# A change to a kernel

A Trainium2 kernel in Tile for eight cores. Each change is traced through the code before it is run; then its result is given, and at the end why.

## The inputs

From the reference program:

~~~python
D_MODEL = 1024
BATCH = 1
SEQ = 512
DEPTH = 2
GRID_W = 64
CTX_LEN = 256
N_MIXERS = 3
Q_BLOCK = 128
ROPE_BASE = 10000.0
NORM_EPS = 1e-6
DIFF_DH = 64
DIFF_HEADS = D_MODEL // (2 * DIFF_DH)
GQA_DH = 128
GQA_HEADS = D_MODEL // GQA_DH
GQA_KV_HEADS = max(GQA_HEADS // 4, 1)
GQA_GROUP = GQA_HEADS // GQA_KV_HEADS
GLA_HEADS = 4
GLA_DK = D_MODEL // 2
GLA_DV = D_MODEL
GLA_DK_H = GLA_DK // GLA_HEADS
GLA_DV_H = GLA_DV // GLA_HEADS
GLA_GATE_RANK = 16
GLA_TAU = 16.0
GLA_CHUNK = 64
FFN_HIDDEN = ((8 * D_MODEL // 3 + 255) // 256) * 256
N_A = len(range(0, DEPTH, N_MIXERS))
N_B = len(range(1, DEPTH, N_MIXERS))
N_C = len(range(2, DEPTH, N_MIXERS))
kernel_name = 'hybrid_diff_gqa_gla_prefix_dit'
~~~

The reference program's inputs, by name, type and shape, before any split over the cores:

~~~text
x: bfloat16 [1, 512, 1024]
c: bfloat16 [1, 1024]
ctx: bfloat16 [1, 256, 1024]
c_ctx: bfloat16 [1024]
ada_w: bfloat16 [2, 1024, 6144]
ada_b: bfloat16 [2, 6144]
norm1_g: bfloat16 [2, 1024]
norm2_g: bfloat16 [2, 1024]
ffn_w_gu: bfloat16 [2, 1024, 5632]
ffn_w_down: bfloat16 [2, 2816, 1024]
diff_w_in: bfloat16 [1, 1024, 3072]
diff_w_out: bfloat16 [1, 1024, 1024]
diff_q_norm: bfloat16 [1, 64]
diff_k_norm: bfloat16 [1, 64]
diff_lambda_q1: bfloat16 [1, 64]
diff_lambda_k1: bfloat16 [1, 64]
diff_lambda_q2: bfloat16 [1, 64]
diff_lambda_k2: bfloat16 [1, 64]
diff_subln: bfloat16 [1, 128]
gqa_w_in: bfloat16 [1, 1024, 1536]
gqa_w_out: bfloat16 [1, 1024, 1024]
gqa_q_norm: bfloat16 [1, 128]
gqa_k_norm: bfloat16 [1, 128]
gla_w_in: bfloat16 [0, 1024, 3072]
gla_gate_w1_fwd: bfloat16 [0, 1024, 16]
gla_gate_w2_fwd: bfloat16 [0, 16, 512]
gla_gate_b_fwd: bfloat16 [0, 512]
gla_gate_w1_bwd: bfloat16 [0, 1024, 16]
gla_gate_w2_bwd: bfloat16 [0, 16, 512]
gla_gate_b_bwd: bfloat16 [0, 512]
gla_out_norm: bfloat16 [0, 256]
gla_w_out: bfloat16 [0, 1024, 1024]
~~~

## The kernel

This version passes the check below. Parts that the changes do not touch are left out, as marked.

~~~python
import math
import numpy as np
import concourse.bass as bass
from concourse import mybir
from concourse.kernels.custom_comms.mesh import tile_mesh_einops_device
BF = mybir.dt.bfloat16
FH = mybir.dt.float16
F32 = mybir.dt.float32
FR = mybir.dt.float32r
ACTF = mybir.ActivationFunctionType
OP = mybir.AluOpType
AX = mybir.AxisListType
# ... lines 13 to 15 left out
LAMBDA_INIT = 0.2
NM = 32
N = 256
HID = 352
KT = [(0, 128), (128, 128), (256, 96)]
def input_shard_spec():
    return {
        "x": (None, ALL, None),
        "ctx": (None, ALL, None),
        "c": (None, ALL),
        "c_ctx": (ALL,),
        "ada_w": (None, ALL, None),
        "ffn_w_down": (None, ALL, None),
    }
def rope_tables(dh):
    q = dh // 4
    half = dh // 2
    inv = (10000.0 ** (-np.arange(0, half, 2, dtype=np.float32) / np.float32(half))).astype(np.float32)
    tok = np.arange(512)
    tok = tok.reshape(8, 2, 32).transpose(1, 0, 2).reshape(-1)
    cos = np.zeros((128, 512), np.float32)
    sin = np.zeros((128, 512), np.float32)
    for p in range(128):
        d = p % dh
        pos = (tok // 64 if d < half else tok % 64).astype(np.float32)
        ang = pos * inv[(d % half) % q]
        cos[p] = np.cos(ang)
        sign = -1.0 if (d % half) < q else 1.0
        sin[p] = sign * np.sin(ang)
    return cos, sin
def kernel(tc, ins, outs):
    nc = tc.nc
    out = outs[0][0] if len(outs[0].shape) == 3 else outs[0]
    cos0, sin0 = rope_tables(64)
    cos1, sin1 = rope_tables(128)
    tabs = {n: nc.inline_tensor(a, name=n) for n, a in dict(cos0=cos0, sin0=sin0, cos1=cos1, sin1=sin1).items()}
    eye = np.eye(128, dtype=np.float32)
    blk = np.zeros((128, 128), np.float32)
    blk[:64, :64] = 1
    blk[64:, 64:] = 1
    perm = np.zeros((128, 128), np.float32)
    for m in range(128):
        perm[m + 32 if (m % 64) < 32 else m - 32, m] = 1.0
    c16 = nc.inline_tensor(np.concatenate([eye, blk, perm, np.ones((128, 128), np.float32)], 1).astype(np.float16), name="c16")
    cf32 = nc.inline_tensor(np.concatenate([eye, perm], 1), name="cf32")
    def collective(dst, src, pattern, stream, a2a=False):
        kw = {"rearrange" if a2a else "repeat": pattern}
        tile_mesh_einops_device(tc, dst, src, replica_groups=GROUPS, stream=stream, **kw)
    pid = nc.sync.partition_id()
    with tc.sbuf_pool(name="w", bufs=1) as wp, tc.sbuf_pool(name="act", bufs=1) as ap, \
            tc.sbuf_pool(name="tmp", bufs=2) as tp, tc.psum_pool(name="ps", bufs=1) as pp, \
            tc.manual_schedule(engines={mybir.EngineType.PE, mybir.EngineType.Activation, mybir.EngineType.DVE,
                                        mybir.EngineType.Pool, mybir.EngineType.SP}):
        mark = {"pe": None}
        def mm(*a, **k):
            mark["pe"] = nc.tensor.matmul(*a, **k)
        def bank(shape, dt=F32):
            return pp.tile(shape, dt, name="b", tag="b", bufs=4)
        def load(dst, src, gate=True):
            d = nc.sync.dma_start(out=dst, in_=src)
            if gate and mark["pe"] is not None:
                tc.add_manual_dep(d.ins, mark["pe"].ins.name,
                                  mybir.DependencyInfo(mybir.DependencyClass.Sync, mybir.DependencyReason.DATA), reason="prefetch")
        cvec = ap.tile([128, 2], BF, name="cvec")
        with nc.allow_non_contiguous_dma(reason="two short vectors"):
            nc.sync.dma_start(out=cvec[:, 0:1], in_=ins["c"][:, :].rearrange("o p -> p o"))
            nc.scalar.dma_start(out=cvec[:, 1:2], in_=ins["c_ctx"][:].rearrange("(p o) -> p o", o=1))
        adaA = wp.tile([128, 2048], BF, name="adaA")
        adaB = wp.tile([128, 4096], BF, name="adaB", tag="wd1")
        adaC = wp.tile([128, 6144], BF, name="adaC", tag="gu1")
        nc.sync.dma_start(out=adaA[:], in_=ins["ada_w"][0, :, 0:2048])
        xin = ap.tile([96, 1024], BF, name="xin", tag="mine")
        nc.sync.dma_start(out=xin[0:32, :], in_=ins["ctx"][0])
        nc.sync.dma_start(out=xin[32:96, :], in_=ins["x"][0])
        cst = wp.tile([128, 512], FH, name="cst")
        nc.scalar.dma_start(out=cst[:], in_=c16[:, :])
        ident, blk16, perm16, one16 = (cst[:, i * 128:(i + 1) * 128] for i in range(4))
        vec = wp.tile([128, 128], BF, name="vec")
        nc.vector.memset(vec[:], 0.0)
        vecb = wp.tile([128, 128], BF, name="vecb")
# ... lines 96 to 101 stand in the diff
                return adaC[:, c * 128:(c + 1) * 128]
            return adaA[:, c * 128:(c + 1) * 128] if c < 16 else adaB[:, c * 128 - 2048:c * 128 - 1920]
        w0 = wp.tile([128, 8, 3, 128], BF, name="w0", tag="w0")
        def load_w0(j):
# ... lines 106 to 111 stand in the diff
        nc.vector.reciprocal(ce[:], ce[:])
        cs = ap.tile([128, 2], F32, name="cs")
        nc.vector.tensor_tensor(out=cs[:], in0=ce[:], in1=cvec[:], op=OP.mult)
        ch = ap.tile([128, 4], FH, name="ch")
        nc.vector.tensor_copy(ch[:, 0:2], cs[:])
        nc.vector.tensor_tensor(out=ch[:, 2:4], in0=cs[:], in1=ch[:, 0:2], op=OP.subtract)
        modT = wp.tile([128, 2, 48, 2], F32, name="modT")
        vT = wp.tile([128, 128], F32, name="vT")
        bT = wp.tile([128, 96], F32, name="bT")
        def mod_send(name, pieces):
            n = sum(c1 - c0 for _, c0, c1 in pieces)
            ps = bank([128, 96, 4])
            mine = ap.tile([128, n, 2], F32, name=f"mm{name}")
            every = ap.tile([128, 8, n, 2], F32, name=f"me{name}", tag="ys", bufs=2)
            i = 0
            for l, c0, c1 in pieces:
                for c in range(c0, c1):
                    mm(ps[:, i, :], lhsT=ada(l, c), rhs=ch[:], start=True, stop=True)
                    i += 1
            lo = ap.tile([128, n, 2], F32, name=f"ml{name}")
            nc.vector.tensor_copy(lo[:], ps[:, 0:n, 2:4])
            nc.vector.tensor_tensor(out=mine[:], in0=ps[:, 0:n, 0:2], in1=lo[:], op=OP.add)
            collective(every[:].rearrange("p r a b -> p r (a b)"), mine[:].rearrange("p a b -> p (a b)"), "R p f -> S p R f", "mod")
            return every
        def mod_recv_pool(pieces, every):
            for k in (4, 2, 1):
                nc.gpsimd.tensor_tensor(out=every[:, 0:k], in0=every[:, 0:k], in1=every[:, k:2 * k], op=OP.add)
            i = 0
            for l, c0, c1 in pieces:
                m = c1 - c0
                nc.gpsimd.tensor_tensor(out=modT[:, l, c0:c1, :], in0=every[:, 0, i:i + m, :],
                                        in1=bT[:, l * 48 + c0:l * 48 + c1].unsqueeze(2).to_broadcast([128, m, 2]), op=OP.add)
                i += m
        def mod_recv(name, pieces, every):
            i = 0
            for l, c0, c1 in pieces:
                m = c1 - c0
                red = ap.tile([128, m, 2], F32, name=f"mr{name}{l}")
                nc.vector.reduce_sum(red[:], every[:, :, i:i + m, :].rearrange("p r a b -> p a b r"), axis=AX.X)
                nc.vector.tensor_tensor(out=modT[:, l, c0:c1, :], in0=red[:],
                                        in1=bT[:, l * 48 + c0:l * 48 + c1].unsqueeze(2).to_broadcast([128, m, 2]), op=OP.add)
                i += m
# ... lines 154 to 159 stand in the diff
        pa = [(0, 0, 16)]
# ... lines 161 to 172 stand in the diff
            load(tab[n][:], tabs[n][:, :])
        lamv = ap.tile([128, 4, 64], BF, name="lamv")
        for j, n in enumerate(["diff_lambda_q1", "diff_lambda_k1", "diff_lambda_q2", "diff_lambda_k2"]):
            load(lamv[:, j, :], ins[n][:, :].to_broadcast([128, 64]))
        cf = wp.tile([128, 256], F32, name="cf")
        load(cf[:], cf32[:, :])
        identb = wp.tile([128, 128], BF, name="identb")
        nc.vector.tensor_copy(identb[:], ident)
        oneb = wp.tile([128, 128], BF, name="oneb")
        nc.vector.memset(oneb[:], 1.0)
        epsc = wp.tile([128, 1], F32, name="epsc")
        nc.vector.memset(epsc[:], EPS)
        xT = [ap.tile([128, 8, NM], F32, name=f"xT{c}") for c in range(3)]
        psx = bank([128, 8, 96], BF)
        for t in range(8):
            nc.tensor.transpose(psx[:, t, :], xin[:, t * 128:(t + 1) * 128], identb[0:96, 0:96])
        for c in range(3):
            (nc.vector.tensor_copy if c else nc.scalar.copy)(xT[c][:], psx[:, :, c * NM:(c + 1) * NM])
        sqs, hs, halls = {}, {}, {}
        def square(c):
            sqs[c] = tp.tile([128, 8, NM], BF, name="sq", tag="sq", bufs=3)
            nc.scalar.activation(sqs[c][:], xT[c][:], ACTF.Square)
        def norm_stats(c):
            ps = bank([128, NM])
            for t in range(8):
                mm(ps[:], lhsT=oneb[:], rhs=sqs[c][:, t, :], start=t == 0, stop=t == 7)
            rs = tp.tile([128, NM], F32, name="rs", tag="rs", bufs=3)
            nc.scalar.activation(rs[:], ps[:], ACTF.Ln, scale=1.0 / 1024, bias=epsc[:])
            nc.scalar.activation(rs[:], rs[:], ACTF.Exp, scale=-0.5)
            return rs
        def norm_gain(c, G):
            k = 1 if c == 0 else 0
            xn = tp.tile([128, 8, NM], F32, name="xn", tag="xn", bufs=3)
            nc.vector.tensor_tensor(out=xn[:], in0=xT[c][:], in1=G[:, :, k:k + 1].to_broadcast([128, 8, NM]), op=OP.mult)
# ... lines 207 to 213 stand in the diff
            collective(hall[:], h[:], "R p t f -> S p t R f", c)
            halls[c] = hall[:].rearrange("p t r f -> p t (r f)")
# ... lines 216 to 221 stand in the diff
        psv = bank([128, 128], BF)
        nc.tensor.transpose(psv[0:128, 0:32], vec[0:32, :], identb[0:32, 0:32])
        nc.vector.tensor_copy(vT[:, 0:32], psv[:, 0:32])
        vecp = wp.tile([128, 128], BF, name="vecp")
        for h in range(2):
            nc.gpsimd.tensor_copy(vecp[32:64, :].rearrange("p (a b f) -> p a b f", b=2, f=16)[:, :, h, :],
                                  vec[32:64, :].rearrange("p (a b f) -> p a b f", b=2, f=16)[:, :, 1 - h, :])
        psg = bank([128, 2, 32], BF)
        nc.tensor.transpose(psg[:, 0, :], vec[32:64, :], identb[32:64, 32:64])
        nc.tensor.transpose(psg[:, 1, :], vecp[32:64, :], identb[32:64, 32:64])
        gq = wp.tile([128, 4], F32, name="gq")
        gr = wp.tile([128, 4], F32, name="gr")
        nc.scalar.activation(gq[:, 0:1], psg[:, 0, 0:1], ACTF.Copy, scale=0.125)
        nc.scalar.copy(gq[:, 1:2], psg[:, 0, 1:2])
        nc.scalar.activation(gr[:, 0:1], psg[:, 1, 0:1], ACTF.Copy, scale=0.125)
        nc.scalar.copy(gr[:, 1:2], psg[:, 1, 1:2])
        nc.scalar.activation(gq[:, 2:3], psg[:, 0, 3:4], ACTF.Copy, scale=128 ** -0.5)
        nc.scalar.copy(gq[:, 3:4], psg[:, 0, 4:5])
        sg0 = wp.tile([128, 1], F32, name="sg0")
        nc.scalar.activation(sg0[:], psg[:, 0, 2:3], ACTF.Copy, scale=1.0 - LAMBDA_INIT)
        ropes = {}
        def build_rope(l):
            cg = wp.tile([128, 2, 2, N], F32, name=f"rcos{l}", tag="rcos")
            sg = wp.tile([128, 2, 2, N], F32, name=f"rsin{l}", tag="rsin")
            for dst, n, g in ((cg, "cos", gq), (sg, "sin", gr)):
                for j in range(2):
                    src = tab[f"{n}{l}"][:].rearrange("p (a f) -> p a f", a=2)
                    sc = g[:, 2 * l + j:2 * l + j + 1]
                    if l:
                        nc.gpsimd.tensor_scalar_mul(dst[:, :, j, :], src, sc)
                    else:
                        nc.scalar.activation(dst[:, :, j, :], src, ACTF.Copy, scale=sc)
            ropes[l] = (cg, sg)
# ... lines 255 to 261 stand in the diff
        ls = ap.tile([128, 2], F32, name="ls")
        nc.vector.reduce_sum(ls[:], lp[:], axis=AX.X)
        le = ap.tile([128, 2], F32, name="le")
        nc.scalar.activation(le[:], ls[:], ACTF.Exp)
        nlam = ap.tile([128, 1], F32, name="nlam")
        nc.vector.tensor_tensor(out=nlam[:], in0=le[:, 1:2], in1=le[:, 0:1], op=OP.subtract)
        nc.vector.tensor_scalar_add(nlam[:], nlam[:], -LAMBDA_INIT)
        build_rope(0)
        wo, gu, wd = {}, {}, {}
# ... lines 271 to 351 stand in the diff
            res, ns, L = st["S", l, c, i]
            n = len(res)
            rl = tp.tile([128, 2], F32, name="rl", tag="rl", bufs=4)
            nc.vector.reciprocal(rl[:, 0:n], L[:, 0:n])
            Ds = []
            for s in range(n):
                D = tp.tile([128, 128], FH, name="D", tag="D", bufs=6)
                if s == 0:
                    nc.vector.tensor_scalar_mul(D[:], ident, rl[:, 0:1])
                else:
                    nc.vector.tensor_scalar(out=D[:], in0=ident, scalar1=rl[:, 1:2], scalar2=nlam[:], op0=OP.mult, op1=OP.mult)
                Ds.append(D)
            st["D", l, c, i] = Ds
        def T(l, c, i):
            res, ns, L = st.pop(("S", l, c, i))
            Ds = st.pop(("D", l, c, i))
            nk = ns // 128
            aT = tp.tile([128, 6, 128], FH, name="aT", tag="aT", bufs=2)
            for k0 in range(0, nk, 3):
                k1 = min(k0 + 3, nk)
                pst = bank([128, 3, 128])
                for j in range(k0, k1):
                    for s in range(len(res)):
                        mm(pst[:, j - k0, :], lhsT=res[s][:, j * 128:(j + 1) * 128], rhs=Ds[s][:], start=s == 0, stop=s == len(res) - 1)
                (nc.vector.tensor_copy if k0 == 0 else nc.scalar.copy)(aT[:, k0:k1, :], pst[:, 0:k1 - k0, :])
            st["T", l, c, i] = aT, nk
        def PV(l, c, i):
            aT, nk = st.pop(("T", l, c, i))
            if i == 0:
                st["O", c] = bank([128, N])
            psO = st["O", c]
            for j in range(nk):
                mm(psO[:, i * 128:(i + 1) * 128], lhsT=v16[l][:, j, :], rhs=aT[:, j, :], start=j == 0, stop=j == nk - 1)
        def osq(l, c):
            sq = tp.tile([128, N], BF, name="osq", tag="osq")
            nc.scalar.activation(sq[:], st["O", c][:], ACTF.Square, scale=128 ** -0.5)
            st["osq", c] = sq
        def osend(l, c):
            psO = st.pop(("O", c))
            o = ap.tile([128, N], FH, name=f"o{c}", tag=f"o{c}")
            if l == 0:
                pst = bank([128, N])
                mm(pst[:], lhsT=oneb[:], rhs=st["osq", c][:], start=True, stop=True)
                rs = tp.tile([128, N], F32, name="ors", tag="ors")
                nc.scalar.activation(rs[:], pst[:], ACTF.Ln, bias=epsc[:])
                nc.scalar.activation(rs[:], rs[:], ACTF.Exp, scale=-0.5)
                nc.vector.scalar_tensor_tensor(out=o[:], in0=psO[:], scalar=sg0[:], in1=rs[:], op0=OP.mult, op1=OP.mult)
            else:
                nc.vector.tensor_copy(o[:], psO[:])
# ... lines 401 to 411 stand in the diff
            for t in range(8):
                for hd in range(8):
                    mm(ps[:, t, :], lhsT=wo[l][:, hd, t * 128:(t + 1) * 128], rhs=g[:, hd, :], start=hd == 0, stop=hd == 7)
            residual(c, ps, l, 2)
            square(c)
        def n2(l, c):
            norm_send(c, l, norm_stats(c), norm_gain(c, G2[l]), 3)
        def n1(c):
            norm_send(c, 1, norm_stats(c), norm_gain(c, G1[1]), 0)
        def up(l, c, kt):
            if kt == 0:
                st["a", c] = ap.tile([128, 3, N], FH, name=f"a{c}", tag=f"a{c}")
            a = st["a", c]
            c0, cn = KT[kt]
            ps = bank([128, 2, N])
            for g in range(2):
                for t in range(8):
                    mm(ps[0:cn, g, :], lhsT=gu[l][:, t, g, c0:c0 + cn], rhs=halls[c][:, t, :], start=t == 0, stop=t == 7)
            sg = tp.tile([128, N], F32, name="sg", tag="sg")
            nc.scalar.activation(sg[0:cn], ps[0:cn, 0, :], ACTF.Exp, scale=-1.0)
            nc.vector.tensor_scalar(out=sg[0:cn], in0=sg[0:cn], scalar1=1e18, scalar2=1.0, op0=OP.min, op1=OP.add)
            nc.scalar.activation(sg[0:cn], sg[0:cn], ACTF.Ln)
# ... lines 434 to 603 stand in the diff
        up(1, 2, 2)
# ... lines 605 to 621 stand in the diff
~~~

## The check

Each version is built for the chip and then run in the instruction-level simulator with its race detector on. The run must end, and the outputs must be finite and agree with the reference within bounds. A version can fail by a data race, a semaphore race, a deadlock, NaN or inf, wrong values, a read of memory that it has not written, or a refusal by the build. The simulator fills memory that was never written with NaN and refuses most reads of bytes that still belong to an earlier tile. Tile gives a tile its slot at its first write; tiles of one tag take their slots in the order in which the code first writes them, while other ready work may be reordered; a deadlock over slots is found when the kernel is built. The race detector takes semaphore waits and drains, with what follows from them, as order. Queue order serves between TensorE's matmuls and transposes, except in the row-tile case below; on another engine it does not order a compute instruction's write after an earlier compute instruction's read, whatever the distance. It also counts as data races, when nothing orders them, two engines on one PSUM bank and 32-partition quadrant, reads included; two matmuls from different row tiles of one tiling mode into one bank and quadrant; and two Pool instructions in which different Q7 cores both read or both write the same 16 partitions, the cores being counted from each operand's start partition. A wait on an engine's compute instruction covers its earlier compute instructions. Most reads of SBUF or PSUM bytes last written under another tensor's name are refused, padding included.

## Change 1, to the kernel above

~~~diff
--- before.py
+++ after.py
@@ -96,6 +96,7 @@
         nc.vector.memset(vecb[:], 0.0)
         nc.scalar.dma_start(out=vecb[0:96, :], in_=ins["ada_b"][:, :].rearrange("l (c f) -> (l c) f", f=128))
         nc.scalar.dma_start(out=vec[0:16, :], in_=ins["norm1_g"][:, :].rearrange("l (c f) -> (l c) f", f=128))
+        nc.scalar.dma_start(out=vec[16:32, :], in_=ins["norm2_g"][:, :].rearrange("l (c f) -> (l c) f", f=128))
         nc.scalar.preload_act_table_set("natural_log_exp_and_others")
         def ada(l, c):
             if l:
@@ -106,6 +107,11 @@
             load(w0[:, :, j, :], ins["diff_w_in"][0, :, bass.ds(pid * 128 + 1024 * j, 128)].rearrange("(k p) c -> p k c", p=128))
         load_w0(0)
         load_w0(1)
+        for j, n in enumerate(["diff_q_norm", "diff_k_norm"]):
+            for s in range(2):
+                nc.sync.dma_start(out=vec[32 + j:33 + j, 64 * s:64 * s + 64], in_=ins[n][:, :])
+        for j, n in enumerate(["diff_subln", "gqa_q_norm", "gqa_k_norm"]):
+            nc.sync.dma_start(out=vec[34 + j:35 + j, :], in_=ins[n][:, :])
         ce = ap.tile([128, 2], F32, name="ce")
         nc.scalar.activation(ce[:], cvec[:], ACTF.Exp, scale=-1.0)
         nc.vector.tensor_scalar_add(ce[:], ce[:], 1.0)
@@ -154,6 +160,10 @@
         G1 = [wp.tile([128, 8, 2], F32, name=f"G1{l}") for l in range(2)]
         G2 = [wp.tile([128, 8, 2], F32, name=f"G2{l}") for l in range(2)]
         def gain(dst, l, seg, row, e=nc.vector):
+            if e is nc.vector:
+                e.scalar_tensor_tensor(out=dst[:], in0=modT[:, l, seg * 8:seg * 8 + 8, :], scalar=1.0,
+                                       in1=vT[:, row:row + 8].unsqueeze(2).to_broadcast([128, 8, 2]), op0=OP.add, op1=OP.mult)
+                return
             e.tensor_scalar_add(dst[:], modT[:, l, seg * 8:seg * 8 + 8, :], 1.0)
             e.tensor_tensor(out=dst[:], in0=dst[:],
                                     in1=vT[:, row:row + 8].unsqueeze(2).to_broadcast([128, 8, 2]), op=OP.mult)
@@ -161,12 +171,6 @@
         pb = [(0, 16, 48), (1, 0, 48)]
         ea = mod_send("a", pa)
         load_w0(2)
-        nc.sync.dma_start(out=vec[16:32, :], in_=ins["norm2_g"][:, :].rearrange("l (c f) -> (l c) f", f=128))
-        for j, n in enumerate(["diff_q_norm", "diff_k_norm"]):
-            for s in range(2):
-                nc.sync.dma_start(out=vec[32 + j:33 + j, 64 * s:64 * s + 64], in_=ins[n][:, :])
-        for j, n in enumerate(["diff_subln", "gqa_q_norm", "gqa_k_norm"]):
-            nc.sync.dma_start(out=vec[34 + j:35 + j, :], in_=ins[n][:, :])
         tab = {}
         for n in ("cos0", "sin0"):
             tab[n] = tp.tile([128, 512], F32, name=n, tag="qn" if n == "cos0" else "rot")
@@ -207,7 +211,8 @@
             return xn
         def norm_send(c, l, rs, xn, seg):
             k = 1 if c == 0 else 0
-            nc.vector.tensor_tensor(out=xn[:], in0=xn[:], in1=rs[:].unsqueeze(1).to_broadcast([128, 8, NM]), op=OP.mult)
+            by = rs[:, :, k:k + 1] if len(rs.shape) == 3 else rs[:].unsqueeze(1)
+            nc.vector.tensor_tensor(out=xn[:], in0=xn[:], in1=by.to_broadcast([128, 8, NM]), op=OP.mult)
             h = ap.tile([128, 8, NM], FH, name=f"h{c}", tag=f"h{c}", bufs=2)
             nc.vector.tensor_tensor(out=h[:], in0=xn[:], in1=modT[:, l, seg * 8:seg * 8 + 8, k:k + 1].to_broadcast([128, 8, NM]), op=OP.add)
             hall = ap.tile([128, 8, 8, NM], FH, name=f"hall{c}", tag=f"hall{c}", bufs=2)
@@ -216,6 +221,11 @@
         for c in range(3):
             square(c)
         rss = [norm_stats(c) for c in range(3)]
+        xrs = []
+        for c in range(3):
+            xr = tp.tile([128, 8, NM], F32, name="xr", tag="xn", bufs=3)
+            nc.vector.tensor_tensor(out=xr[:], in0=xT[c][:], in1=rss[c][:].unsqueeze(1).to_broadcast([128, 8, NM]), op=OP.mult)
+            xrs.append(xr)
         psv = bank([128, 128], BF)
         nc.tensor.transpose(psv[:], vecb[:], identb[:])
         nc.vector.tensor_copy(bT[:], psv[:, 0:96])
@@ -255,7 +265,7 @@
         mod_recv("a", pa, ea)
         gain(G1[0], 0, 1, 0)
         for c in range(3):
-            norm_send(c, 0, rss[c], norm_gain(c, G1[0]), 0)
+            norm_send(c, 0, G1[0], xrs[c], 0)
         lp = ap.tile([128, 2, 64], F32, name="lp")
         lamv4 = lamv[:].rearrange("p (a b) f -> p a b f", b=2)
         nc.vector.tensor_tensor(out=lp[:], in0=lamv4[:, :, 0, :], in1=lamv4[:, :, 1, :], op=OP.mult)
@@ -271,81 +281,91 @@
         qk16 = {l: ap.tile([128, 3, 2, N], FH if l else FR, name=f"qk{l}") for l in range(2)}
         v16 = {l: ap.tile([128, 6, 128], FH, name=f"v{l}") for l in range(2)}
         st = {}
-        def qk_mm(l, c, W):
-            ps = bank([128, 2, N])
-            j0 = 1 if (l == 1 and c == 0) else 0
-            for j in range(j0, 2):
+        def qk_mm(l, c, W, js=(0, 1)):
+            if ("ps", c) not in st:
+                st["ps", c] = bank([128, 2, N])
+            ps = st["ps", c]
+            a, b = js[0], js[-1] + 1
+            for j in js:
                 for t in range(8):
                     mm(ps[:, j, :], lhsT=W[:, t, j, :], rhs=halls[c][:, t, :], start=t == 0, stop=t == 7)
+            qh = None
+            if c and l:
+                qh = tp.tile([128, 2, N], FH, name="qh", tag="qh")
+                nc.scalar.copy(qh[:, a:b], ps[:, a:b])
             sq = tp.tile([128, 2, N], FH, name="qsq", tag="qsq")
-            nc.scalar.activation(sq[:, j0:, :], ps[:, j0:, :], ACTF.Square, scale=0.125 if l == 0 else 128 ** -0.5)
-            rot = qn = None
-            if c:
-                cg, sg = ropes[l]
-                qn = tp.tile([128, 2, N], F32, name="qn", tag="qn")
-                rot = tp.tile([128, 2, N], F32, name="rot", tag="rot")
-                if l == 0:
-                    nc.vector.stream_shuffle(rot[:], ps[:], [(i + 16) % 32 for i in range(32)])
-                    nc.vector.tensor_tensor(out=qn[:], in0=ps[:], in1=cg[:, c - 1], op=OP.mult)
-                    nc.vector.tensor_tensor(out=rot[:], in0=rot[:], in1=sg[:, c - 1], op=OP.mult)
-                    nc.vector.tensor_tensor(out=qn[:], in0=qn[:], in1=rot[:], op=OP.add)
-                else:
-                    qh = tp.tile([128, 2, N], FH, name="qh", tag="qsq")
-                    nc.scalar.copy(qh[:], ps[:])
-                    nc.vector.tensor_tensor(out=qn[:], in0=ps[:], in1=cg[:, c - 1], op=OP.mult)
-                    rot = (rot, qh)
-            st["qk", c] = (ps, sq, j0, rot, qn)
+            nc.scalar.activation(sq[:, a:b], ps[:, a:b], ACTF.Square, scale=0.125 if l == 0 else 128 ** -0.5)
+            st["qk", c, js] = (sq, qh)
+        def qk_rope(l, c, js=(0, 1)):
+            ps = st["ps", c]
+            a, b = js[0], js[-1] + 1
+            cg, sg = ropes[l]
+            qn = tp.tile([128, 2, N], F32, name="qn", tag="qn")
+            rot = tp.tile([128, 2, N], F32, name="rot", tag="rot")
+            src = ps
+            if l:
+                src = bank([128, 2, N])
+                mm(src[:, a:b], lhsT=perm16, rhs=st["qk", c, js][1][:, a:b], start=True, stop=True)
+            else:
+                nc.vector.stream_shuffle(rot[:, a:b], ps[:, a:b], [(i + 16) % 32 for i in range(32)])
+                src = rot
+            nc.vector.tensor_tensor(out=qn[:, a:b], in0=ps[:, a:b], in1=cg[:, c - 1, a:b], op=OP.mult)
+            nc.vector.tensor_tensor(out=rot[:, a:b], in0=src[:, a:b], in1=sg[:, c - 1, a:b], op=OP.mult)
+            nc.vector.tensor_tensor(out=qn[:, a:b], in0=qn[:, a:b], in1=rot[:, a:b], op=OP.add)
+            st["rope", c, js] = qn
         def v_mm(l, c, W):
             ps = bank([128, 2, 128])
             for i in range(2):
                 for t in range(8):
                     mm(ps[:, i, :], lhsT=halls[c][:, t, i * 128:(i + 1) * 128], rhs=W[:, t, 2, :], start=t == 0, stop=t == 7)
             nc.scalar.copy(v16[l][:, 2 * c:2 * c + 2, :], ps[:])
-        def qk_post(l, c):
-            ps, sq, j0, rot, qn = st.pop(("qk", c))
+        def qk_stat(l, c, js=(0, 1)):
+            sq, _ = st["qk", c, js]
+            a, b = js[0], js[-1] + 1
             pst = bank([128, 2, N])
-            mm(pst[:, j0:, :], lhsT=blk16 if l == 0 else one16, rhs=sq[:, j0:, :], start=True, stop=True)
+            mm(pst[:, a:b], lhsT=blk16 if l == 0 else one16, rhs=sq[:, a:b], start=True, stop=True)
             rs = tp.tile([128, 2, N], F32, name="qrs", tag="qrs")
-            nc.scalar.activation(rs[:, j0:, :], pst[:, j0:, :], ACTF.Ln, bias=epsc[:])
-            nc.scalar.activation(rs[:, j0:, :], rs[:, j0:, :], ACTF.Exp, scale=-0.5)
+            nc.scalar.activation(rs[:, a:b], pst[:, a:b], ACTF.Ln, bias=epsc[:])
+            nc.scalar.activation(rs[:, a:b], rs[:, a:b], ACTF.Exp, scale=-0.5)
+            st["rs", c, js] = rs
+        def qk_fin(l, c, js=(0, 1)):
+            rs = st["rs", c, js]
+            a, b = js[0], js[-1] + 1
             q16 = qk16[l][:, c, :, :]
-            if l == 1 and c:
-                rot, qh = rot
-                psr = bank([128, 2, N])
-                mm(psr[:], lhsT=perm16, rhs=qh[:], start=True, stop=True)
-                nc.vector.tensor_tensor(out=rot[:], in0=psr[:], in1=ropes[l][1][:, c - 1], op=OP.mult)
-                nc.vector.tensor_tensor(out=qn[:], in0=qn[:], in1=rot[:], op=OP.add)
             if c == 0:
-                for j in range(1, j0 - 1, -1):
-                    nc.vector.scalar_tensor_tensor(out=q16[:, j, :], in0=ps[:, j, :], scalar=gq[:, 2 * l + j:2 * l + j + 1], in1=rs[:, j, :],
-                                                   op0=OP.mult, op1=OP.mult)
+                for j in reversed(js):
+                    nc.vector.scalar_tensor_tensor(out=q16[:, j, :], in0=st["ps", c][:, j, :], scalar=gq[:, 2 * l + j:2 * l + j + 1],
+                                                   in1=rs[:, j, :], op0=OP.mult, op1=OP.mult)
             else:
-                nc.vector.tensor_tensor(out=q16[:], in0=qn[:], in1=rs[:], op=OP.mult)
+                nc.vector.tensor_tensor(out=q16[:, a:b], in0=st["rope", c, js][:, a:b], in1=rs[:, a:b], op=OP.mult)
+            if 0 in js or (l == 1 and c == 0):
+                st.pop(("ps", c))
         def S(l, c, i):
             chunks = (0,) if (l == 0 and c == 0) else (0, 1, 2)
             ns = len(chunks) * N
             qk = qk16[l]
             subs = 2 if l == 0 else 1
-            pss = [pp.tile([128, 1024], F32, name="s", tag="s", bufs=2) for _ in range(subs)]
             qs = slice(i * 128, (i + 1) * 128)
-            if l == 0:
-                for a in range(0, len(chunks), 2):
-                    b = min(a + 2, len(chunks))
-                    for s in range(2):
-                        pr = slice(64 * s, 64 * s + 64)
-                        mm(pss[s][:, a * N:b * N].rearrange("p (a f) -> p a f", f=N), lhsT=qk[pr, c, 0, qs], rhs=qk[pr, a:b, 1, :], start=True, stop=True)
+            L = tp.tile([128, 2], F32, name="L", tag="L", bufs=4)
+            nm = tp.tile([128, 2], F32, name="nm", tag="nm", bufs=4)
+            if len(chunks) == 1:
+                both = pp.tile([128, 2, 512], F32, name="s", tag="s", bufs=2)
+                pss = [both[:, s, 0:N] for s in range(2)]
             else:
-                for a in range(0, len(chunks), 2):
-                    b = min(a + 2, len(chunks))
-                    mm(pss[0][:, a * N:b * N].rearrange("p (a f) -> p a f", f=N), lhsT=qk[:, c, 0, qs], rhs=qk[:, a:b, 1, :], start=True, stop=True)
+                pss = [pp.tile([128, 1024], F32, name="s", tag="s", bufs=2)[:, 0:ns] for _ in range(subs)]
+            for a in range(0, len(chunks), 2):
+                b = min(a + 2, len(chunks))
+                for s in range(subs):
+                    pr = slice(64 * s, 64 * s + 64) if subs == 2 else slice(0, 128)
+                    mm(pss[s][:, a * N:b * N].rearrange("p (a f) -> p a f", f=N), lhsT=qk[pr, c, 0, qs], rhs=qk[pr, a:b, 1, :], start=True, stop=True)
+            if len(chunks) == 1:
+                nc.vector.reduce_max(nm[:], both[:, :, 0:N], axis=AX.X, negate=True)
             res = []
-            L = tp.tile([128, 2], F32, name="L", tag="L", bufs=4)
             for s in range(subs):
-                ps = pss[s]
-                nm = tp.tile([128, 1], F32, name="nm", tag="nm", bufs=4)
-                nc.vector.reduce_max(nm[:], ps[:, 0:ns], axis=AX.X, negate=True)
+                if len(chunks) > 1:
+                    nc.vector.reduce_max(nm[:, s:s + 1], pss[s], axis=AX.X, negate=True)
                 P = tp.tile([128, 768], FH, name="P", tag="P", bufs=6)
-                nc.scalar.activation(P[:, 0:ns], ps[:, 0:ns], ACTF.Exp, bias=nm[:], accum_out=L[:, s:s + 1])
+                nc.scalar.activation(P[:, 0:ns], pss[s], ACTF.Exp, bias=nm[:, s:s + 1], accum_out=L[:, s:s + 1])
                 res.append(P)
             st["S", l, c, i] = res, ns, L
         def DG(l, c, i):
@@ -401,11 +421,12 @@
             og = ap.tile([128, 8, NM], FH, name=f"og{c}", tag=f"og{c}")
             collective(og[:], o[:].rearrange("p (s f) -> p s f", s=8), "R p S f -> S p R f", c, a2a=True)
             st["og", c] = og
-        def residual(c, ps, l, seg):
+        def residual(c, ps, l, seg, t0=0, n=8):
             k = 1 if c == 0 else 0
-            t = tp.tile([128, 8, NM], F32, name="rt", tag="rt", bufs=2)
-            nc.vector.tensor_tensor(out=t[:], in0=ps[:], in1=modT[:, l, seg * 8:seg * 8 + 8, k:k + 1].to_broadcast([128, 8, NM]), op=OP.mult)
-            nc.vector.tensor_tensor(out=xT[c][:], in0=xT[c][:], in1=t[:], op=OP.add)
+            t = tp.tile([128, n, NM], F32, name="rt", tag="rt", bufs=2)
+            g = modT[:, l, seg * 8 + t0:seg * 8 + t0 + n, k:k + 1]
+            nc.vector.tensor_tensor(out=t[:], in0=ps[:], in1=g.to_broadcast([128, n, NM]), op=OP.mult)
+            nc.vector.tensor_tensor(out=xT[c][:, t0:t0 + n, :], in0=xT[c][:, t0:t0 + n, :], in1=t[:], op=OP.add)
         def oproj(l, c):
             g = st.pop(("og", c))
             ps = bank([128, 8, NM])
@@ -434,170 +455,223 @@
             nc.scalar.activation(sg[0:cn], sg[0:cn], ACTF.Exp, scale=-1.0)
             nc.vector.tensor_tensor(out=sg[0:cn], in0=ps[0:cn, 0, :], in1=sg[0:cn], op=OP.mult)
             nc.vector.tensor_tensor(out=a[0:cn, kt, :], in0=sg[0:cn], in1=ps[0:cn, 1, :], op=OP.mult)
-        def down(l, c):
+        def down(l, c, parts=1):
             a = st["a", c]
-            ys = ap.tile([128, 8, 8, NM], FH, name="ys", tag="ys", bufs=2)
-            for t in range(0, 8, 2):
-                ps = bank([128, 2, N])
+            n = 8 // parts
+            for h in range(parts):
+                ys = ap.tile([128, 8, n, NM], FH, name="ys", tag="ys", bufs=2)
+                pss = [bank([128, 2, N]) for _ in range(n // 2)]
                 for u in range(2):
                     for kt, (c0, cn) in enumerate(KT):
-                        mm(ps[:, u, :], lhsT=wd[l][0:cn, kt, (t + u) * 128:(t + u + 1) * 128], rhs=a[0:cn, kt, :], start=kt == 0, stop=kt == 2)
-                src = ps[:].rearrange("p u (s f) -> p s u f", s=8)
-                if t % 4:
-                    nc.vector.tensor_copy(ys[:, :, t:t + 2, :], src)
-                else:
-                    nc.scalar.copy(ys[:, :, t:t + 2, :], src)
-            yr = ap.tile([128, 8, 8, NM], FH, name="yr", tag="yr", bufs=2)
-            collective(yr[:].rearrange("p r t f -> p r (t f)"), ys[:].rearrange("p s t f -> p s (t f)"), "R p S f -> S p R f", c, a2a=True)
-            st["y", c] = yr
-        def ysum(l, c):
-            yr = st.pop(("y", c))
-            ps = bank([128, 8, NM])
+                        for v in range(n // 2):
+                            t = h * n + 2 * v + u
+                            mm(pss[v][:, u, :], lhsT=wd[l][0:cn, kt, t * 128:(t + 1) * 128], rhs=a[0:cn, kt, :], start=kt == 0, stop=kt == 2)
+                for v in range(n // 2):
+                    src = pss[v][:].rearrange("p u (s f) -> p s u f", s=8)
+                    (nc.vector.tensor_copy if v % 2 else nc.scalar.copy)(ys[:, :, 2 * v:2 * v + 2, :], src)
+                yr = ap.tile([128, 8, n, NM], FH, name="yr", tag="yr", bufs=2)
+                collective(yr[:].rearrange("p r t f -> p r (t f)"), ys[:].rearrange("p s t f -> p s (t f)"), "R p S f -> S p R f",
+                           c if h == 0 else "half", a2a=True)
+                st["y", c, h] = yr
+        def ysum(l, c, h=0, parts=1):
+            yr = st.pop(("y", c, h))
+            n = 8 // parts
+            ps = bank([128, n, NM])
             for r in range(8):
                 mm(ps[:], lhsT=ident, rhs=yr[:, r, :, :], start=r == 0, stop=r == 7)
-            residual(c, ps, l, 5)
+            residual(c, ps, l, 5, h * n, n)
             if l == 0:
                 square(c)
-        def load_wo(l):
-            wo[l] = wp.tile([128, 8, 1024], BF, name=f"wo{l}", tag=f"wo{l}")
+        queue = []
+        def ld(n):
+            for _ in range(n):
+                dst, src = queue.pop(0)()
+                load(dst, src)
+        def want(store, key, shape, tag, pieces):
+            def one(dst_of, src):
+                def go():
+                    if key not in store:
+                        store[key] = wp.tile(shape, BF, name=f"w_{tag}_{key}", tag=tag)
+                    return dst_of(store[key]), src
+                return go
+            for dst_of, src in pieces:
+                queue.append(one(dst_of, src))
+        def want_wo(l):
             src = ins["diff_w_out" if l == 0 else "gqa_w_out"][0].rearrange("(k p) c -> p k c", p=128)
-            for i in range(0, 8, 2):
-                load(wo[l][:, i:i + 2, :], src[:, i:i + 2, :])
-        def load_gu(l):
-            gu[l] = wp.tile([128, 8, 2, HID], BF, name=f"gu{l}", tag=f"gu{l}")
+            want(wo, l, [128, 8, 1024], f"wo{l}", [((lambda t, i=i: t[:, i:i + 2, :]), src[:, i:i + 2, :]) for i in range(0, 8, 2)])
+        def want_gu(l):
+            pieces = []
             for g in range(2):
                 src = ins["ffn_w_gu"][l, :, bass.ds(pid * HID + 2816 * g, HID)].rearrange("(k p) c -> p k c", p=128)
-                for i in range(0, 8, 4):
-                    load(gu[l][:, i:i + 4, g, :], src[:, i:i + 4, :])
-        def load_wd(l):
-            wd[l] = wp.tile([128, 3, 1024], BF, name=f"wd{l}", tag=f"wd{l}")
-            load(wd[l][:, 0:2, :], ins["ffn_w_down"][l, 0:256, :].rearrange("(k p) c -> p k c", p=128))
-            load(wd[l][0:96, 2, :], ins["ffn_w_down"][l, 256:352, :])
-        def load_w1():
+                pieces += [((lambda t, i=i, g=g: t[:, i:i + 4, g, :]), src[:, i:i + 4, :]) for i in range(0, 8, 4)]
+            want(gu, l, [128, 8, 2, HID], f"gu{l}", pieces)
+        def want_wd(l):
+            pieces = [((lambda t, i=i, n=n: t[0:n, i, :]), ins["ffn_w_down"][l, i * 128:i * 128 + n, :]) for i, n in enumerate([128, 128, 96])]
+            want(wd, l, [128, 3, 1024], f"wd{l}", pieces)
+        ws = {0: w0}
+        def want_w1():
             kv = pid // 4
-            w1 = wp.tile([128, 8, 3, 128], BF, name="w1", tag="w0")
-            for j, off in enumerate([pid * 128, kv * 128 + 1024, kv * 128 + 1280]):
-                load(w1[:, :, j, :], ins["gqa_w_in"][0, :, bass.ds(off, 128)].rearrange("(k p) c -> p k c", p=128))
-            return w1
+            want(ws, 1, [128, 8, 3, 128], "w0",
+                 [((lambda t, j=j: t[:, :, j, :]), ins["gqa_w_in"][0, :, bass.ds(off, 128)].rearrange("(k p) c -> p k c", p=128))
+                  for j, off in enumerate([pid * 128, kv * 128 + 1024, kv * 128 + 1280])])
+        want_wo(0)
+        want_gu(0)
+        want_wd(0)
+        want_w1()
+        want_wo(1)
+        want_gu(1)
+        want_wd(1)
         qk_mm(0, 0, w0)
         for h in range(2):
             load(adaB[:, h * 2048:(h + 1) * 2048], ins["ada_w"][0, :, (h + 1) * 2048:(h + 2) * 2048])
         for h in range(3):
             load(adaC[:, h * 2048:(h + 1) * 2048], ins["ada_w"][1, :, h * 2048:(h + 1) * 2048])
         v_mm(0, 0, w0)
-        qk_post(0, 0)
+        qk_stat(0, 0)
+        qk_fin(0, 0)
         qk_mm(0, 1, w0)
+        qk_rope(0, 1)
+        v_mm(0, 1, w0)
+        qk_stat(0, 1)
+        qk_fin(0, 1)
         S(0, 0, 0)
-        v_mm(0, 1, w0)
-        qk_post(0, 1)
-        qk_mm(0, 2, w0)
-        load_wo(0)
+        S(0, 0, 1)
+        qk_mm(0, 2, w0, (1,))
+        qk_mm(0, 2, w0, (0,))
+        ld(4)
+        qk_rope(0, 2, (1,))
+        qk_stat(0, 2, (1,))
+        qk_fin(0, 2, (1,))
         DG(0, 0, 0)
-        S(0, 0, 1)
+        v_mm(0, 2, w0)
+        DG(0, 0, 1)
+        qk_rope(0, 2, (0,))
+        qk_stat(0, 2, (0,))
         T(0, 0, 0)
-        v_mm(0, 2, w0)
-        qk_post(0, 2)
-        DG(0, 0, 1)
+        T(0, 0, 1)
+        qk_fin(0, 2, (0,))
+        S(0, 1, 0)
+        ld(3)
         PV(0, 0, 0)
-        T(0, 0, 1)
         PV(0, 0, 1)
         osq(0, 0)
-        S(0, 1, 0)
         eb = mod_send("b", pb)
-        load_gu(0)
         DG(0, 1, 0)
         osend(0, 0)
         S(0, 1, 1)
         T(0, 1, 0)
-        load_wd(0)
+        ld(1)
         DG(0, 1, 1)
         S(0, 2, 0)
         PV(0, 1, 0)
+        ld(2)
         T(0, 1, 1)
         mod_recv_pool(pb, eb)
         gain(G2[0], 0, 4, 16, nc.gpsimd)
         gain(G1[1], 1, 1, 8, nc.gpsimd)
         gain(G2[1], 1, 4, 24, nc.gpsimd)
         DG(0, 2, 0)
-        oproj(0, 0)
         S(0, 2, 1)
         PV(0, 1, 1)
         osq(0, 1)
-        n2(0, 0)
+        oproj(0, 0)
         T(0, 2, 0)
+        ld(1)
         DG(0, 2, 1)
         osend(0, 1)
+        n2(0, 0)
         PV(0, 2, 0)
         T(0, 2, 1)
         PV(0, 2, 1)
         osq(0, 2)
-        w1 = load_w1()
-        oproj(0, 1)
+        ld(1)
         osend(0, 2)
-        n2(0, 1)
         for n in ("cos1", "sin1"):
             tab[n] = tp.tile([128, 512], F32, name=n, tag="qn" if n == "cos1" else "rot")
             load(tab[n][:], tabs[n][:, :])
-        up(0, 0, 0)
         psg = bank([128, 2])
         nc.tensor.matmul(psg[:], lhsT=cf[:, 128:256], rhs=gq[:, 2:4], start=True, stop=True)
         nc.vector.tensor_copy(gr[:, 2:4], psg[:])
+        oproj(0, 1)
+        up(0, 0, 0)
+        n2(0, 1)
+        build_rope(1)
         up(0, 0, 1)
-        build_rope(1)
+        ld(1)
         oproj(0, 2)
         up(0, 0, 2)
+        ld(1)
         n2(0, 2)
-        load_wo(1)
         up(0, 1, 0)
         down(0, 0)
+        ld(1)
         up(0, 1, 1)
+        ld(1)
         up(0, 1, 2)
-        load_gu(1)
+        ld(1)
         ysum(0, 0)
         up(0, 2, 0)
+        ld(1)
         down(0, 1)
-        load_wd(1)
         n1(0)
         up(0, 2, 1)
+        ld(1)
         up(0, 2, 2)
+        ld(1)
         ysum(0, 1)
         down(0, 2)
+        w1 = ws[1]
         n1(1)
-        qk_mm(1, 0, w1)
+        qk_mm(1, 0, w1, (1,))
         v_mm(1, 0, w1)
-        qk_post(1, 0)
+        qk_stat(1, 0, (1,))
+        qk_fin(1, 0, (1,))
+        ysum(0, 2)
         qk_mm(1, 1, w1)
+        ld(1)
+        n1(2)
+        qk_rope(1, 1)
+        qk_stat(1, 1)
         v_mm(1, 1, w1)
-        ysum(0, 2)
-        qk_post(1, 1)
-        n1(2)
-        qk_mm(1, 2, w1)
-        v_mm(1, 2, w1)
-        qk_post(1, 2)
+        qk_fin(1, 1)
+        ld(1)
+        qk_mm(1, 2, w1, (1,))
+        ld(1)
+        qk_rope(1, 2, (1,))
+        qk_stat(1, 2, (1,))
+        qk_mm(1, 2, w1, (0,))
+        qk_fin(1, 2, (1,))
         S(1, 1, 0)
         S(1, 1, 1)
+        ld(1)
+        qk_rope(1, 2, (0,))
+        qk_stat(1, 2, (0,))
+        v_mm(1, 2, w1)
         DG(1, 1, 0)
+        qk_fin(1, 2, (0,))
+        S(1, 2, 0)
         T(1, 1, 0)
-        S(1, 2, 0)
         DG(1, 1, 1)
         PV(1, 1, 0)
         T(1, 1, 1)
-        S(1, 2, 1)
         DG(1, 2, 0)
         PV(1, 1, 1)
         osend(1, 1)
+        S(1, 2, 1)
         T(1, 2, 0)
+        PV(1, 2, 0)
         DG(1, 2, 1)
-        PV(1, 2, 0)
+        ld(1)
+        oproj(1, 1)
         T(1, 2, 1)
+        n2(1, 1)
         PV(1, 2, 1)
         osend(1, 2)
-        oproj(1, 1)
-        n2(1, 1)
+        up(1, 1, 0)
         oproj(1, 2)
+        up(1, 1, 1)
         n2(1, 2)
-        for kt in range(3):
-            up(1, 1, kt)
+        up(1, 1, 2)
         up(1, 2, 0)
         down(1, 1)
         up(1, 2, 1)
@@ -605,17 +679,21 @@
         mine = ap.tile([64, 1024], BF, name="mine", tag="mine")
         every = wp.tile([64, 8, 1024], BF, name="every", tag="wo0")
         outr = out.rearrange("(r k i) d -> k i r d", r=8, k=2)
-        def final(c):
+        def final(c, hs=(0, 1), stream=None):
             pr = slice((c - 1) * 32, c * 32)
-            for half in range(2):
+            for half in hs:
                 ps = bank([32, 512])
                 for t in range(4):
                     nc.tensor.transpose(ps[:, t * 128:(t + 1) * 128], xT[c][:, half * 4 + t, :], cf[:, 0:128])
                 (nc.vector.tensor_copy if half else nc.scalar.copy)(mine[pr, half * 512:(half + 1) * 512], ps[:])
-            collective(every[pr], mine[pr, :], "R p f -> S p R f", c)
-            nc.sync.dma_start(out=outr[c - 1], in_=every[pr])
+            f = slice(hs[0] * 512, hs[-1] * 512 + 512)
+            collective(every[pr, :, f], mine[pr, f], "R p f -> S p R f", stream or c)
+            nc.sync.dma_start(out=outr[c - 1][:, :, f], in_=every[pr, :, f])
+        assert not queue
         ysum(1, 1)
-        down(1, 2)
+        down(1, 2, 2)
         final(1)
-        ysum(1, 2)
-        final(2)
+        ysum(1, 2, 0, 2)
+        final(2, (0,))
+        ysum(1, 2, 1, 2)
+        final(2, (1,), "half")
~~~

### Trace

1. Hunks in order.
   - vec[16:32] moves to the scalar queue, and rows 32 to 36 of vec move up on sync.
   - `gain` becomes one `scalar_tensor_tensor` on DVE.
   - `norm_send` takes a gain tile or statistics. Tiles `xr` are added (tag xn, 3 slots).
   - The qk functions split by `js`, with bank `st["ps", c]` shared, and a new tag qh appears.
   - `S` puts both layer-0 context halves in one s tile, and nm grows to two columns.
   - `residual`, `down` and `ysum` take parts. `down` holds up to four b banks, and stream "half" is new.
   - Weight loads become a queue, the schedule is reordered, and `final` splits by half.

2. vec: are the moved writes complete before the first read? `nc.vector.memset(vec[:], 0.0)` stands before all of them. The reads are the transposes of `vec[0:32, :]` and `vec[32:64, :]` and the Pool copies, all later in the code. The writes name the same tile, so Tile puts the waits there. Rows 37 to 63 hold the memset zeros.

3. Layer-0 norm arithmetic. `xr` is xT·rs. `norm_send(c, 0, G1[0], xrs[c], 0)` sees a 3-D shape, so `by = rs[:, :, k:k + 1]` is [128,8,1] broadcast to 32. The result is xT·rs·G plus shift, as before. Later calls pass a [128,32] tile and take the other branch. G1[0] is written by `gain(G1[0], 0, 1, 0)` just before, as (modT+1)·vT, with two SBUF inputs both at partition 0. Tag xn holds exactly three xr; the next xn comes in `n2(0, 0)`, after all three were consumed.

4. Split qk on c=2, layer 0. `qk_mm(0, 2, w0, (1,))` opens one 2 KiB bank and fills columns 256:512. ACT squares those, then `(0,)` writes columns 0:256 of the same bank. Can the second group's start spoil the first? The first group is finished, and the Trainium skill's PSUM page says a first matmul clears bits, not data, so `qk_rope(0, 2, (1,))` still reads valid numbers. PE against ACT on this bank is one tensor, and Tile serializes two engines on a bank of a tensor. The pop occurs when 0 is in js; for layer 1, c=0, the condition `l == 1 and c == 0` pops. No stale ("ps", c) survives into layer 1.

5. Unwritten halves: sq, qh, rot, qn and rs are written in a:b only. Every read also uses a:b: `rhs=sq[:, a:b]`, `[1][:, a:b]`, `st["rope", c, js][:, a:b]`. For js=(1,) that is 1:2 throughout. q and k of qk16 are complete before use: `S(1, 1, 0)` needs c=2, j=1, finished by `qk_fin(1, 2, (1,))`, and q of c=1 from `qk_fin(1, 1)`. `S(1, 2, 0)` follows `qk_fin(1, 2, (0,))`.

6. `S` with one chunk: `both` is [128,2,512] fp32, two banks. s=0 uses rows 0:64 into bank 0, and s=1 rows 64:128 into bank 1 (offset 2048 bytes), so different row tiles meet no common bank. `reduce_max` over [128,2,256] gives [128,2] = nm. ACT reads nm[:, s:s+1]. For layer 1 column 1 is neither written nor read. Tag s stays 2 slots × 2 banks, and b has 4 banks: 8 in all.

7. Slot deadlock on b. A cycle needs a bank whose last reader is later in the code than the fifth live bank's first write. Long-lived banks are ps (qk) and O.
   - During T(0,0,0) only ps2 is held. During T(0,1,1) only O1 is held, and during T(1,2,1) only O2.
   - `qk_rope(1, 1)` holds ps1 and src, then pst: three.
   - `down(0, 0)` wants four banks. O2 went at `osend(0, 2)`, and the up banks before it have their readers already issued. The same holds at down(0,1), down(0,2), just before `qk_mm(1, 0, ...)`, and at down(1,1).
   - In `down`, u=0, kt=0 first-writes v=0,1,2,3 in order. Each bank runs kt 0,1,2 for u=0, then u=1, so no two groups are open in one bank. Column t=2v+u goes to ys 2v:2v+2 correctly.

8. Other tags.
   - qn: cos0, c1, c2(1), c2(0), cos1, (1,1), (1,2)(1), (1,2)(0), 2 slots. Each third needs the one two before; c2(0) needs c1, read by `qk_fin(0, 1)` earlier. The last needs (1,1), finished. rot follows the same order.
   - qh: the third needs (1,1), read in `qk_rope(1, 1)`.
   - P: six at S(0,1,0); the seventh needs S(0,0,0), read by T earlier. D behaves alike.
   - aT: T(0,0,0) and T(0,0,1) fill two; T(0,1,0) follows both PVs.
   - yr: the second half's yr needs yr of (1,1), whose reader `ysum(1, 1)` stands before `down(1, 2, 2)`.

9. Load queue: 4 wo0, 4 gu0, 3 wd0, 3 w1, 4 wo1, 4 gu1, 3 wd1 = 25. The calls take 4, 3, 1, 2, 1 (11, wd0 complete before down(0,0)), 1, 1, 1 (14, w1 complete before `w1 = ws[1]`), then 1 each to 18 (wo1), 20 after up(0,2,2), 22 after `qk_fin(1, 1)` (gu1), then 23, 24, and 25 after `DG(1, 2, 1)`. `assert not queue` holds. gu0 is complete at 8, before up(0,0,0). w1 takes w0's slot after `v_mm(0, 2, w0)`; gu1 and wd1 take ada slots after mod_send("b").

10. SBUF, since qh adds 2048 bytes per partition. Per-partition totals:
    - Pool w: 4096+8192+12288+1024+768+6144+768+512+384+256+1024+512+16384·2+11264+6144+8192, plus small tiles, about 94,500.
    - Pool act: ys 10240, yr 8192, hall 24576, h 3072, qk 9216, v 3072, a 4608, xT 3072, o and og 3072, mine 2048, lamv and lp 1024, mod pieces 1664, small 224: 74,080.
    - tmp: qn and rot 8192, sq 1536, rs 384, xn 3072, qsq 2048, qh 2048, qrs 4096, L, nm and rl 384, P 9216, D 1536, aT 3072, osq 1024, ors, rt and sg 6144: 42,752.
    - The sum is about 211,300 against about 212,800. It fits by about 1.5 KiB. Whatever the collective helper itself allocates is not printed.

11. Tail. `ysum(1, 2, 0, 2)` updates xT[2][:, 0:4], and `final(2, (0,))` transposes exactly t=0..3. The second half uses 4..7 and residual's `seg * 8 + t0`. mine[32:64] and every[32:64] are cut at column 512, so the two halves share no bytes. h=0 goes on stream 2 and h=1 on "half", then the finals on the same pair. A string stream already exists ("mod"). `every` in tag wo0 follows `oproj(0, 2)`. The helper's inner signals are not shown.

12. Weighing: no printed line yields a race, a slot cycle, a wrong index or an unwritten read. The riskiest new access is the shared ps bank written for j=0 between reads of j=1, closed by the finished first group and Tile's same-bank serialization. What remains is the thin SBUF margin and the unseen helper under the new stream. The forecast is a pass.

Verdict before the run: it passes the check (chance of passing: 80 in 100).

### Result

The version passed the check.

## Why change 1 passed

A near version read memory that it had not written, or went out of bounds:

~~~text
concourse.bass_interp.WorkerFailure: Worker process crashed during simulation: 1 (exit code 1), 2 (exit code 1), 3 (exit code 1), 4 (exit code 1), 5 (exit code 1), 6 (exit code 1), 7 (exit code 1), 8 (exit code 1)
Worker 1 raised RuntimeError: Attempt to read data for sbuf tensor w_wd1_1_1923 (id: 251) accessed memory that's potentially conflicting with
- adaB_114 (line 84, id: 8)
(The other workers' errors are in this exception's `raised`, and on stderr.)
~~~

From that version to this one:

~~~diff
--- before.py
+++ after.py
@@ -635,4 +635,5 @@
         v_mm(1, 1, w1)
         qk_fin(1, 1)
+        ld(1)
         qk_mm(1, 2, w1, (1,))
         ld(1)
@@ -643,4 +644,5 @@
         S(1, 1, 0)
         S(1, 1, 1)
+        ld(1)
         qk_rope(1, 2, (0,))
         qk_stat(1, 2, (0,))
@@ -688,4 +690,5 @@
             collective(every[pr, :, f], mine[pr, f], "R p f -> S p R f", stream or c)
             nc.sync.dma_start(out=outr[c - 1][:, :, f], in_=every[pr, :, f])
+        assert not queue
         ysum(1, 1)
         down(1, 2, 2)
~~~

The weakest place is the hand-spread prefetch. `want_*` queues 25 pieces: wo0 4, gu0 4, wd0 3, w1 3, wo1 4, gu1 4, wd1 3. A tile holds only what the `ld` calls have popped. Here they pop 4+3+1+2 = 10, and fifteen `ld(1)` make 25. The last stands after `DG(1, 2, 1)`, well before `down(1, 1)` reads `wd[1]`.

The near version lacks the `ld(1)` after `qk_fin(1, 1)` and the one after `S(1, 1, 1)`, so it pops 23. The 23rd piece creates wd1 and fills kt=0 only. The pieces for kt=1 and kt=2 stay queued, and `down(1, 1)` reads `wd[l][0:cn, kt, ...]` for all three.

wd1 shares tag `wd1` with `adaB`, so those columns still hold adaB's bytes. The message names exactly that pair, `w_wd1_1_1923` and `adaB_114`. The matmul is likely the kt=1 one of `down(1, 1)`; the message does not name it.

The deciding rule is the check's refusal of a read of bytes last written under another tensor's name. The two calls supply the data. `assert not queue` adds a build-time guard, which passes here because 25 equals 25. In the kernel before the change, `load_wd(1)` issued the whole load at once, so nothing could be left over.

On a chip. No chip run of this version is shown, and a pass in the simulator leaves that open.

The trace in hindsight. The forecast was right. Step 9 decided it: it counted 25 queued pieces and 25 popped, placed wd1 at 23 to 25, and closed on `assert not queue`, which is the very count the near version misses by two. Its milestones 11, 14, 18, 20 and 22 recount correctly. The space sum of step 10 also recounts: 94,500 + 74,080 + 42,752 = 211,332 against about 212,800. Step 7 overcounts, harmlessly: the last reader of ps2 is in `qk_rope(0, 2, (0,))`, before `T(0, 0, 0)`, since `qk_fin` for c=2 reads only the rope and rs tiles, so by that step's own test no b bank is held there. Likewise ps1 and src have their last readers in `qk_rope(1, 1)`, before pst is written.

The result settles for the build and simulator the doubts over the collective helper's own SBUF use and the "half" stream, which steps 10 and 11 left to code not printed. Step 12 ranked the shared ps bank as riskiest, while the near run failed on the queue.

To carry over. When a change replaces whole weight loads by a queue drained at scattered calls, add up pieces queued and popped, and check that each tile's last piece is popped before its first reader. A tag with one slot (`bufs=1`), shared with an earlier tile, leaves foreign bytes wherever the earlier tile wrote and a piece is missing.
